# A change to a kernel

A Trainium2 kernel in raw Bass. Each change is traced through the code before it is run; then its result is given, and at the end why.

## The inputs

From the reference program:

~~~python
D_MODEL = 1024
BATCH = 1
SEQ = 256
DEPTH = 2
MEM_LEN = 256
HEAD_DIM = 64
SELF_WIDTH = 3 * D_MODEL // 4
N_MOBA_HEADS = SELF_WIDTH // HEAD_DIM
N_DIFF_HEADS = SELF_WIDTH // (2 * HEAD_DIM)
N_MEM_HEADS = 4
MEM_WIDTH = N_MEM_HEADS * HEAD_DIM
A_IN = 3 * SELF_WIDTH + MEM_WIDTH
B_IN = SELF_WIDTH + MEM_WIDTH
D_FF = 4 * D_MODEL
MOBA_BLOCK = 256
MOBA_TOPK = 3
Q_BLOCK = 128
MOBA_Q_CHUNK = 32
ROPE_THETA = 10000.0
EPS = 1e-6
NEG = -1e30
N_A_LAYERS = DEPTH // 2
N_B_LAYERS = DEPTH - N_A_LAYERS
DEPTH_2 = 1
CHUNK = 64
MIX_WIDTH = D_MODEL
A_WIDTH = MIX_WIDTH // 2
B_WIDTH = MIX_WIDTH - A_WIDTH
A_HEADS = A_WIDTH // HEAD_DIM
B_HEADS = B_WIDTH // HEAD_DIM
KV_LATENT = 128
IDX_HEADS = 4
IDX_DIM = 32
TOPK_MAX = 256
NUM_BUCKETS = 32
MAX_DISTANCE = 128
ROPE_BASE = 10000.0
RMS_EPS = 1e-6
GN_EPS = 1e-5
FFN_HIDDEN = ((-(-(8 * D_MODEL) // 3) + 255) // 256) * 256
IN_WIDTH = sum(IN_SIZES)
IN_OFFSETS = [int(o) for o in np.cumsum(IN_SIZES)[:-1]]
def setup_inputs(seed=0):
    out = dict(first_inputs(seed))
    for name, value in second_inputs(seed + 1).items():
        if name != "x":
            out[name + "_2"] = value
    return out
def setup_inputs(seed=0):
    import zlib
    import numpy as np
    out = dict(_drawn_inputs(seed))
    spreads = {}
    factors = {'a_lambda': 3.282,
     'a_mem_norm': 8.0,
     'kv_norm': 4.868,
     'b_norm_attn': 8.0,
     'b_mem_norm': 8.0,
     'q_norm_w_2': 8.0,
     'k_norm_w_2': 8.0,
     'kv_norm_w_2': 6.984,
     'rel_bias_2': 5.981,
     'ret_gn_w_2': 7.887,
     'ret_gn_b_2': 6.938,
     'norm2_w_2': 4.229}
    for name, (base, spread) in spreads.items():
        noise = np.random.default_rng([zlib.crc32(name.encode()), seed]).standard_normal(out[name].shape)
        drawn = base * np.exp(spread * noise) if base else spread * noise
        out[name] = __import__('jax').numpy.asarray(drawn.astype(out[name].dtype))
    for name, factor in factors.items():
        out[name] = (out[name] * factor).astype(out[name].dtype)
    return out
~~~

## The kernel

This version passes the check below. Parts that the changes do not touch are left out, as marked.

~~~python
from contextlib import ExitStack
import math
import numpy as np
import concourse.bass as bass
from concourse import mybir
F32 = mybir.dt.float32
F32R = mybir.dt.float32r
BF16 = mybir.dt.bfloat16
ACT = mybir.ActivationFunctionType
ALU = mybir.AluOpType
AX_X = mybir.AxisListType.X
P = 128
TOK = 256
NT = TOK // P
D = 1024
KT = D // P
DH = 64
COLS = 512
# ... lines 19 to 24 left out
CHUNKS = DFF // COLS
# ... lines 26 to 42 left out
SMALL = 292
# ... lines 44 to 46 left out
def shape_tables():
    half = DH // 2
    pos = np.arange(TOK, dtype=np.float32)[:, None]
# ... lines 50 to 64 left out
    t = np.arange(TOK, dtype=np.float64)[:, None]
# ... lines 66 to 69 left out
def build(nc, A, out):
# ... lines 71 to 89 left out
    STEPS = []
    count = Step()
    count.t, count.hi, count.chunk, count.s, count.o, count.item, count.resid = 0, 0, 0, 0, 0, 0, 0
    count.rstd, count.rope, count.exp, count.relu2, count.osq, count.ss = 0, 0, 0, 0, 0, 0
    count.decayed, count.w, count.dots = 0, 0, 0
    free = {}
    def add(kind):
        st = Step()
        st.kind = kind
        STEPS.append(st)
        return st
    ctx = ExitStack()
    with ctx:
# ... lines 103 to 106 left out
        raw = sb("raw", [P, RING, UK * COLS])
        whi = sb("whi", [P, RING, UK * COLS], F32R)
        wlo = sb("wlo", [P, RING, UK * COLS], F32R)
        x = sb("x", [P, NT, D])
        set_hi = [sb(f"set{i}_hi", [P, KT, TOK], F32R) for i in range(2)]
        set_lo = [sb(f"set{i}_lo", [P, KT, TOK], F32R) for i in range(2)]
        o_nat = sb("o_nat", [P, NT, D])
        zq = sb("zq", [P, 2, NT, COLS])
        rt = sb("rope_tmp", [P, 2, COLS])
        qk = sb("qk", [P, 24, TOK])
        v = sb("v", [P, NT, SELF])
        e = sb("e", [P, 2, COLS])
        wT = sb("wT", [P, 2, COLS])
        memkv = sb("memkv", [P, 2, COLS])
# ... lines 121 to 133 left out
        selmask = sb("selmask", [P, NT, TOK], BF16)
        stat = sb("stat", [P, STATS])
        newton = sb("newton", [P, 2, 16])
        minus_half = sb("minus_half", [P, 16])
        junk1 = sb("junk1", [P, P], BF16)
        rel8 = sb("rel8", [32, 8])
        mem_nat = o_nat
        hidden = zq[:, 0, :, :]
# ... lines 142 to 153 stand in the diff
        onehot = e[0:32, 0, :]
        biasvec = e[0:8, 1, :]
        grow = [qk[0:len(group) * KT, 23 - i, 0:P] for i, group in enumerate((GAINS[:FIRST], GAINS[FIRST:]))]
        headq = qk[:, 0:16, :].rearrange("p (b c) n -> p b c n", c=2)
        ncol = [0]
        def col(n):
            ncol[0] += n
            assert ncol[0] <= STATS, ncol
            return stat[:, ncol[0] - n:ncol[0]]
        pb = lambda n: ctx.enter_context(nc.psum_tensor(n, [P, COLS], F32))
        Pb = [pb(f"proj{i}") for i in range(2)]
        Tb = [pb(f"turn{i}") for i in range(2)]
        Sb = [pb(f"score{i}") for i in range(2)]
# ... lines 167 to 173 left out
        mul_done = sem("mul_done")
# ... lines 175 to 177 left out
        chunk_evac = sem("chunk_evac")
# ... lines 179 to 199 left out
        qsq_done = sem("qsq_done")
        decayed = sem("decayed")
        yc_done = sem("yc_done")
        ysq_done = sem("ysq_done")
# ... lines 204 to 240 left out
        def multiply(u, lhs, k0, use, bank, start, stop, hold=False, tiles=range(NT)):
            st = add("multiply")
            st.u, st.lhs, st.k0, st.use, st.bank, st.start = u, lhs, k0, use, bank, start
            st.stop, st.freed, st.tiles = stop, [free[bank, t] for t in range(NT)] if start else None, tiles
# ... lines 245 to 251 left out
        def half_around(action, us, h, lhs, use, bank="P"):
            done = multiply_around(action, us[h], lhs, UK * h, use, bank, h == 0, h == 1)
            split(us[h] + AHEAD)
            return done
        def evacuate(u, pieces, scale, slot_free=None, silu=False, bank="P"):
            st = add("evacuate")
            st.u, st.pieces, st.scale, st.chunk = u, pieces, scale, count.chunk
            st.slot_free, st.silu, st.bank = slot_free, silu, bank
            for t in range(NT):
                free[bank, t] = (chunk_evac, 2 * count.chunk + t + 1)
            count.chunk += 1
            return st
        def rope(slot, n, table):
            st = add("rope")
            st.slot, st.n, st.table, st.chunk, st.rope = slot, n, table, count.chunk, count.rope
# ... lines 267 to 293 left out
        def scores(kind, pair, t, q, k, need):
            it = Step()
            it.kind, it.pair, it.t, it.q, it.k, it.need = kind, pair, t, q, k, need
            it.n, it.buf, it.i, it.nm = P * (t + 1), len(ITEMS) % 2, len(ITEMS), col(2)
            it.rs, it.before = col(2), ITEMS[-2] if len(ITEMS) > 1 else None
            if kind == "mem":
                it.n = TOK
            if kind == "diff":
                both = (col(2), col(2)) if t == 0 else ITEMS[-1].both
# ... lines 303 to 331 left out
        def residual(half, bank, u, scale):
            st = add("residual")
            st.half, st.bank, st.u, st.scale, st.r = half, bank, u, scale, count.resid
            count.resid += 2
            for t in range(NT):
                free[bank, t] = (resid_done, st.r + t + 1)
            return st
        def statistics(src, ready, factor=None, kind="plain"):
            st = add("statistics")
            st.src, st.ready, st.n, st.ss, st.rs = src, ready, count.rstd, col(2), col(2)
            st.what, st.factor = kind, factor
            if kind == "final":
                st.ss2, st.r2 = col(2), col(2)
            st.sums = count.ss
            count.ss += 2 if kind == "final" else 1
# ... lines 347 to 360 left out
        def out_units(w, rows=(0, 512)):
            return [unit(w, r, [(c, COLS)]) for r in rows for c in (0, COLS)]
        def mul_chunk_half(us, h, lhs, uses, bank="P", mixed=()):
# ... lines 364 to 386 left out
        ev = evacuate(memA[1], mem_pieces(0), rs_mem)
# ... lines 388 to 403 left out
        ev = evacuate(vm[1], [((0, 256), lambda t: v[:, t, 512:768]), ((256, 512), lambda t: zq[:, 0, t, 0:256])],
# ... lines 405 to 411 left out
        multiply(v0[0], 0, 0, x1[0], "P", True, False, hold=True, tiles=[0])
# ... lines 413 to 415 left out
        multiply(v0[0], 0, 0, x1[0], "P", True, False, hold=True, tiles=[1])
# ... lines 417 to 421 left out
        ev = evacuate(v0[1], [((0, 512), lambda t: v[:, t, 0:512])], rs_x)
# ... lines 423 to 444 left out
            multiply(memB[h], 1, UK * h, mB[h], "P", h == 0, h == 1, hold=True, tiles=[t])
# ... lines 446 to 465 left out
        ev = evacuate(memB[1], mem_pieces(1), rs_mem, slot_free=zfree[1])
# ... lines 467 to 495 left out
        def memory_keys():
            return turn_heads(zq[:, 1], [0, 1], mem_keys, chunk_ready(memB_chunk))[-1]
# ... lines 498 to 500 left out
        def mlp_units(w_up, w_down):
            base = len(UNITS)
            up = lambda j: [unit(w_up, h * UK * P, [(j * COLS, COLS)]) for h in range(2)]
            down = lambda j: [unit(w_down, j * COLS, [(c * COLS, COLS)]) for c in range(2)]
# ... lines 505 to 530 left out
        def mlp_end(base, gain, scale):
# ... lines 532 to 535 left out
            r0 = residual(0, "S", ul, scale)
# ... lines 537 to 540 left out
            return a, residual(1, "O", ul + 1, scale), ul + 1
        sc, base = mlp(A["a_w_up"][0], A["a_w_down"][0], 1, uses_a, r, g_at("a_norm_mlp"))
        a0, r1, last = mlp_end(base, g_at("b_norm_attn"), sc)
# ... lines 544 to 555 left out
        evacuate(q1[1], [((0, 512), lambda t: zq[:, 1, t, :])], rs_b, slot_free=zfree[1])
        r1_ = rope(1, 256, rope1)
        turn_kv = lambda h: turn_operand(x, h, [(g_at("kv_norm"), 0, UK * h)], (resid_done, r1.r + 2), 2 * last + 2)[-1]
        xk = [half_around(lambda: turn_kv(h), q0, h, 1, xb[h], "O") for h in range(2)]
        evacuate(q0[1], [((0, 512), lambda t: zq[:, 0, t, :])], rs_b, slot_free=zfree[0], bank="O")
        r0_ = rope(0, 512, rope1)
        qm_use = half_around(lambda: turn_heads(zq[:, 1], [0, 1, 2, 3], heads(0, 4, 4), rope_ready(r1_.rope))[-1],
# ... lines 563 to 566 left out
        evacuate(k0[1], [((0, 512), lambda t: zq[:, 1, t, :])], rs_b, slot_free=zfree[1])
# ... lines 568 to 570 left out
        q_use = turn_heads(zq[:, 0], [0, 1, 2, 3], heads(0, 0, 4), rope_ready(r0_.rope))[-1]
        zfree[0] = q_use + 1
        memV = (chunk_evac, 2 * memB_chunk + 2)
        mul_chunk_half(kv1, 0, 0, xk, mixed=(m[2], m[3]))
        attend(m[0], memV); attend(m[1], memV); turn_weights(m[2]); turn_weights(m[3])
        k_use = turn_heads(zq[:, 1], [0, 1, 2, 3], pairs(0, 16, 4), rope_ready(r2_.rope))[-1]
# ... lines 577 to 582 left out
        ev = evacuate(kv1[1], [((0, 256), lambda t: zq[:, 0, t, 0:256]), ((256, 512), lambda t: v[:, t, 0:256])],
                      rs_b, slot_free=zfree[0])
        v_first = (chunk_evac, 2 * ev.chunk + 2)
# ... lines 586 to 589 left out
        k2_use = turn_heads(zq[:, 0], [0, 1], pairs(0, 20, 2), rope_ready(r3_.rope))[-1]
# ... lines 591 to 594 left out
        ev = evacuate(v1[1], [((0, 512), lambda t: v[:, t, 256:768])], rs_b)
        v_all = (chunk_evac, 2 * ev.chunk + 2)
# ... lines 597 to 607 left out
        st = add("late_loads")
        st.o, st.e = count.o, ITEMS[-1].exp + 1
        sc, base = mlp(A["b_w_up"][0], A["b_w_down"][0], 0, uses_a, r, g_at("b_norm_mlp"))
        a0, r1, last = mlp_end(base, g_at("norm1_w_2"), sc)
        w = A["w_in_2"][0]
        sm = [unit(w, h * UK * P, [(512, SMALL)]) for h in range(2)]
        at = 512 + SMALL
        kb, qb, vb, qa, gb = (chunk_units(w, [(c, COLS)]) for c in (at + COLS, at, at + 2 * COLS, 0, at + 3 * COLS))
# ... lines 616 to 619 left out
        add("bias_load").u = last
# ... lines 621 to 623 left out
        ev = evacuate(sm[1], [((0, SMALL), lambda t: zs[:, t, :])], rs_2)
        small = add("small_norm")
        small.chunk, small.ss, small.rs = ev.chunk, col(2), col(2)
        mul_chunk_half(kb, 1, 0, xb, "S")
        evacuate(kb[1], [((0, 512), lambda t: zq[:, 1, t, :])], rs_2, slot_free=zfree[1], bank="S")
# ... lines 629 to 637 left out
        evacuate(qb[1], [((0, 512), lambda t: zq[:, 0, t, :])], rs_2, slot_free=zfree[0], bank="O")
        rq = rope(0, 512, rope2)
        def index_scores(t):
            n = P * (t + 1)
            per = COLS // n
            st = add("index_scores")
            st.t, st.n, st.per, st.use, st.banks, st.dots = t, n, per, sn_use, [], count.dots
            st.m8, st.ind = col(8), col(4)
            for b in range(4 // per):
                count.dots += 1
                st.banks.append(s_use((dots_done, count.dots)))
            return st
        def retention_scores(p, after):
            st = add("retention_scores")
            st.p, st.use, st.banks, st.after = p, max(kb_use, qb_use), [], after
            for a in range(2):
                count.decayed += 1
                st.banks.append(s_use((decayed, count.decayed)))
        def retention_out(p):
            st = add("retention_out")
            st.p, st.need = p, vr_need
            st.o, st.o_free = o_use()
            return o_full, st.o + 1
        def idx_item(p, t):
            return scores("idx", p, t, p, qk[:, Q_KA, :], max(ka_use, qa_use))
        def select(ix, first, last):
            st = add("select")
            st.st, st.rounds = ix, (first, last)
# ... lines 666 to 668 left out
            multiply(us[h], 0, UK * h, use[h], "P", h == 0, h == 1, hold=True, tiles=[t])
# ... lines 670 to 672 left out
        kava.use, kava.s, kava.ss, kava.rs = sn_use, s_use((kava_done, 1)), col(2), col(2)
# ... lines 674 to 678 left out
        i1 = index_scores(1)
        kb_use = turn_heads(zq[:, 1], [0, 1, 2, 3], heads(0, 4, 4), rope_ready(rk.rope))[-1]
        zfree[1] = kb_use + 1
        step("index_sum", i1)
        tile(vb, 1, 0, xb)
        select(i0, 0, 4)
# ... lines 685 to 687 left out
        ev = evacuate(vb[1], [((0, 512), lambda t: v[:, t, 0:512])], rs_2)
        vr_need = (chunk_evac, 2 * ev.chunk + 2)
        qb_use = turn_heads(zq[:, 0], [0, 1, 2, 3], pairs(0, Q_QB, 4), rope_ready(rq.rope))[-1]
# ... lines 691 to 693 left out
        r = retention_out(0)
        retention_scores(1, r)
        select(i0, 4, 8)
        tile(qa, 0, 1, xb)
        split(qa[0] + AHEAD)
        r = retention_out(1)
        retention_scores(2, r)
        ka_use = turn_heads(sn[:, :, 0, :].rearrange("p t n -> p t n"), [0], pairs(0, Q_KA, 1),
                            lambda t: (ka_done, t + 1))[-1]
# ... lines 703 to 718 stand in the diff
        split(gb[0] + AHEAD)
        tile(gb, 1, 0, xb)
        qa_use = turn_heads(zq[:, 0], [0, 1, 2, 3], heads(0, 0, 4), lambda t: (qn_done, t + 1))[-1]
        zfree[0] = qa_use + 1
        st = add("gain_load")
        st.free = zfree[0]
        step("group_scale", group)
        tile(gb, 1, 1, xb)
# ... lines 727 to 729 left out
        evacuate(gb[1], [((0, 512), lambda t: zq[:, 1, t, :])], rs_2, slot_free=zfree[1], silu=True)
        group.gate = (chunk_evac, 2 * count.chunk)
        turn_weights(d[0]); turn_weights(d[1])
        d += [idx_item(2, 0), idx_item(3, 0)]
        step("group_gate", group)
# ... lines 735 to 737 left out
        o2 = turn_operand(o_nat, 1, [(None, 1, UK)], (ob_done, 2), 0)[-1]
# ... lines 739 to 741 left out
        multiply(ua, 1, UK, o2, "P", True, False, hold=True, tiles=[0])
# ... lines 743 to 745 left out
        multiply(ua, 1, UK, o2, "P", True, False, hold=True, tiles=[1])
        mix(d[6]); mix(d[7]); turn_weights(d[6]); turn_weights(d[7])
        split(ua + AHEAD)
        multiply(ub, 1, UK, o2, "S", True, False, hold=True, tiles=[0])
        attend(d[6], va_need)
        o_a = attend(d[7], va_need)
        o1 = turn_operand(o_nat, 0, [(None, 1, 0)], (o_evac, o_a), 0)[-1]
        multiply(ub, 1, UK, o2, "S", True, False, hold=True, tiles=[1])
# ... lines 754 to 779 left out
        st = add("ffn")
        st.base, st.uset, st.hset, st.t0, st.hi0 = fbase, 1, 0, count.t, count.hi
        st.relu0, st.rs = count.relu2, rs_f
        st.freed = {b: [free[b, t] for t in range(NT)] for b in "PSO"}
        st = add("store")
        st.u, st.rs, st.r = len(UNITS) - 1, rs_f, count.resid
# ... lines 786 to 802 left out
        def _(sp):
# ... lines 804 to 810 left out
            def load_mlp(base, w_up, w_down):
                with sp.Fori(0, CHUNKS - 1) as j:
                    for c in range(4):
# ... lines 814 to 817 left out
                        for i in range(2):
                            if c < 2:
                                rows = (c * UK + 2 * i) * P
                                src = w_up[rows:rows + 2 * P, bass.ds(j * COLS + COLS, COLS)]
                            else:
                                src = w_down[bass.ds(j * COLS + 2 * i * P, 2 * P), (c - 2) * COLS:(c - 1) * COLS]
# ... lines 824 to 841 left out
            def load_gains(group):
                names = (GAINS[:FIRST], GAINS[FIRST:])[group]
                for i, g in enumerate(names):
                    g_ap = A[g] if len(A[g].shape) == 1 else A[g][0]
                    sp.dma_start(grow[group][i * KT:(i + 1) * KT, :], g_ap.rearrange("(k p) -> k p", p=P))\
                      .then_inc(gains_landed[group], 16)
            def load_constants():
# ... lines 849 to 852 left out
                sp.dma_start(rt[:, 0, 0:256], A["a_lambda"][0].rearrange("a d -> (a d)").partition_broadcast(P))\
# ... lines 854 to 865 left out
            def load_memory(h):
                cols = slice(h * COLS, (h + 1) * COLS)
# ... lines 868 to 887 left out
            last = STEPS[-1]
            for i, (half, t) in enumerate((c, t) for c in range(2) for t in range(NT)):
                sp.wait_ge(resid_done, last.r + i + 1)
                sp.dma_start(out_rows[:, t, half * COLS:(half + 1) * COLS], x[:, t, half * COLS:(half + 1) * COLS])\
# ... lines 892 to 894 left out
        def _(pool):
# ... lines 896 to 900 left out
            def inverse_rms(dst, ss, n, eps=EPS):
                width = dst.shape[1]
                var, r2 = newton[:, 0, 0:width], newton[:, 1, 0:width]
                behind(pool.tensor_scalar(var, ss, 1.0 / n, eps, ALU.mult, ALU.add))
# ... lines 905 to 910 left out
            def inverse_of_sums(dst, ss, n, eps=EPS):
                sums[0] += 1
                pool.wait_ge(sum_done, sums[0])
                inverse_rms(dst, ss, n, eps).then_inc(inverse_done, 1)
            def do_rope(st):
                nh = st.n // DH
                for t in range(NT):
                    pool.wait_ge(chunk_evac, 2 * (st.chunk - 1) + t + 1)
                    if st.rope or t:
                        pool.wait_ge(rope_done, 2 * st.rope + t)
                    z = zq[:, st.slot, t, 0:st.n].rearrange("p (h d) -> p h d", d=DH)
                    zh = zq[:, st.slot, t, 0:st.n].rearrange("p (h x d) -> p h x d", x=2, d=DH // 2)
                    t1 = rt[:, 0, 0:st.n].rearrange("p (h d) -> p h d", d=DH)
                    t2 = rt[:, 1, 0:st.n].rearrange("p (h x d) -> p h x d", x=2, d=DH // 2)
                    cos = st.table[:, t, 0:64].unsqueeze(1).broadcast_to([P, nh, DH])
                    pool.tensor_tensor(t1, z, cos, ALU.mult)
                    for i in range(2):
                        sin = st.table[:, t, 64 + 32 * i:96 + 32 * i].unsqueeze(1).broadcast_to([P, nh, DH // 2])
                        last = pool.tensor_tensor(t2[:, :, i, :], zh[:, :, 1 - i, :], sin, ALU.mult)
                    behind(last)
                    pool.tensor_tensor(zq[:, st.slot, t, 0:st.n], rt[:, 0, 0:st.n], rt[:, 1, 0:st.n], ALU.add)\
                        .then_inc(rope_done, 1)
            for st in STEPS:
# ... lines 934 to 958 left out
                elif st.kind == "statistics":
                    pool.wait_ge(ss_done, st.sums + 1)
                    ins = inverse_rms(st.rs, st.ss, D)
                    if st.what == "square":
                        behind(ins)
                        ins = pool.tensor_tensor(st.rs, st.rs, st.rs, ALU.mult)
                    ins.then_inc(rstd_done, 1)
                    if st.what == "final":
                        pool.wait_ge(ss_done, st.sums + 2)
                        behind(inverse_rms(st.r2, st.ss2, D))
                        pool.tensor_tensor(st.rs, st.rs, st.r2, ALU.mult).then_inc(rstd_done, 1)
                elif st.kind == "diff_norm":
                    pool.wait_ge(osq_done, st.items[1].osq)
                    inverse_rms(st.ors, st.oss, P).then_inc(inverse_done, 1)
                elif st.kind == "late_loads":
# ... lines 974 to 1002 stand in the diff
            def split_hi(u):
                if u >= N_UNITS:
                    return
                act.wait_ge(landed[slot[u]], 32 * fills[u])
                if prev[u] is not None:
                    act.wait_ge(mul_done, 2 * prev[u] + 2)
                act.activation(shaped(whi, u), shaped(raw, u), ACT.Copy).then_inc(hi_done, 1)
            def split_hi_loop(u, j, j0, per):
# ... lines 1011 to 1013 left out
            def mlp_chunk(st, j, peel, last=False):
# ... lines 1015 to 1021 left out
                if last:
                    hidden_hi(st, j + 1, 0, 2)
                one(u0 + 3)
            def relu(multiplied, bank=Pb):
                for t in range(NT):
                    act.wait_ge(mul_done, multiplied + (t + 1))
                    act.activation(hidden[:, t, :], bank[t][:], ACT.Relu).then_inc(relu_done, 1)
# ... lines 1029 to 1036 left out
            def hidden_hi(st, j, k0, per):
                for b in range(2):
                    act.wait_ge(t_full, j * 2 + (st.t0 + b + 1))
                    k = k0 + per * b
                    act.activation(set_hi[st.uset][:, k:k + per, :], Tb[(st.t0 + b) % 2][:, 0:per * TOK], ACT.Copy)\
                       .then_inc(t_hi, 1)
            def silu(st, multiplied, bank=Pb):
                for t in range(NT):
                    act.wait_ge(mul_done, multiplied + (t + 1))
                    act.activation(zq[:, 1, t, 0:FCHUNK], bank[t][:, 0:FCHUNK], ACT.Silu, scale=st.rs.rs[:, t:t + 1])\
                       .then_inc(silu_done, 1)
            def biases(h):
                return bass.AP(bias_dram.tensor, h * 512, [[1, P], [512, 4], [1, TOK]])
            banks = {"P": Pb, "S": Sb, "O": Ob}
            for st in STEPS:
# ... lines 1052 to 1057 left out
                elif st.kind == "statistics":
# ... lines 1059 to 1061 left out
                    for r, ss in enumerate([st.ss, st.ss2] if st.what == "final" else [st.ss]):
                        if r:
                            act.wait_ge(x_normed, 1)
                        for t in range(NT):
                            ins = act.activation(junk[:, t, :], st.src[:, t, :], ACT.Square, accum_out=ss[:, t:t + 1])
                        ins.then_inc(ss_done, 1)
                elif st.kind == "turn_operand":
                    for b in range(2):
# ... lines 1070 to 1073 left out
                        for g, s, k0 in st.gains:
# ... lines 1075 to 1077 left out
                            else:
                                kk = 4 * st.half + 2 * b
                                act.wait_ge(gain_cols, 1 if g < FIRST * KT else 3)
                                for i in range(2):
                                    ins = act.activation(set_hi[s][:, k + i, :], Tb[n % 2][:, i * TOK:(i + 1) * TOK],
                                                         ACT.Copy, scale=gcol[:, g + kk + i:g + kk + i + 1])
                        ins.then_inc(t_hi, 1)
                elif st.kind == "evacuate":
                    act.wait_ge(rstd_done, st.scale.n_done)
                    for t in range(NT):
# ... lines 1088 to 1090 left out
                        for i, ((a, b), dst) in enumerate(st.pieces):
                            ins = act.activation(dst(t), banks[st.bank][t][:, a:b], ACT.Silu if st.silu else ACT.Copy,
                                                 scale=st.scale.rs[:, t:t + 1])
                        ins.then_inc(chunk_evac, 1)
# ... lines 1095 to 1112 left out
                elif st.kind == "scores":
# ... lines 1114 to 1119 left out
                    for c in range(2):
                        dst = e[:, it.buf, c * it.n:(c + 1) * it.n]
                        src = Sb[it.s % 2][:, c * it.n:(c + 1) * it.n]
                        ins = act.activation(dst, src, ACT.Exp, bias=it.nm[:, c:c + 1], scale=SCALE,
                                             accum_out=it.rs[:, c:c + 1])
                    ins.then_inc(exp_done, 1)
                elif st.kind == "attend":
                    it = st.it
                    if it.kind == "diff":
# ... lines 1129 to 1131 left out
                        act.activation(junk1[:], Ob[it.o % 2][:, 0:P], ACT.Square, accum_out=it.oss).then_inc(osq_done, 1)
# ... lines 1133 to 1140 left out
                    act.wait_ge(t_full, st.free)
                    for i, g in enumerate(("ret_gn_w_2", "ret_gn_b_2")):
                        act.dma_start(gn[:, i, :], A[g][0].partition_broadcast(P)).then_inc(gn_landed, 16)
                elif st.kind == "index_scores":
                    for b in range(4 // st.per):
                        s = st.banks[b][0]
                        act.wait_ge(s_full, s + 1)
                        if st.t == 1 and b == 0:
                            act.wait_ge(dots_used, 1)
# ... lines 1150 to 1155 stand in the diff
                    for t in range(NT):
                        act.activation(sn[:, t, 1, 0:DH], Sb[s % 2][:, t * P:t * P + DH], ACT.Copy)
                        ins = act.activation(v[:, t, 512:512 + DH], Sb[s % 2][:, t * P + DH:t * P + P], ACT.Copy)
                    ins.then_inc(kava_done, 1)
                elif st.kind == "mlp":
                    relu(2 * (st.base + 1), Ob)
                    mlp_chunk(st, 0, 0)
                    with act.Fori(1, CHUNKS - 2) as j:
                        mlp_chunk(st, j, 1)
                    mlp_chunk(st, CHUNKS - 2, CHUNKS - 2, last=True)
                elif st.kind == "ffn":
                    act.wait_ge(rstd_done, st.rs.n_done)
# ... lines 1168 to 1174 left out
        def _(pe):
# ... lines 1176 to 1192 left out
            banks = {"P": Pb, "S": Sb, "O": Ob}
            def turn_gains(group):
                n = (FIRST, len(GAINS) - FIRST)[group] * KT
                pe.wait_ge(gains_landed[group], 16 * (n // KT))
                if group:
                    pe.wait_ge(gain_cols, 1)
                pe.transpose(Sb[gain_s[group] % 2][:, 0:n], grow[group], ident[0:n, 0:n]).then_inc(s_full, 1)
# ... lines 1200 to 1207 left out
            def mlp_chunk(st, j, peel, first, last=False):
# ... lines 1209 to 1222 left out
                for c, b in enumerate("SO"):
                    u = u0 + 2 + c
                    pe.wait_ge(lo_done, at(u + 1, 4))
                    for t in range(NT):
                        if first:
                            wait(st.freed[b][t])
                        half_unit(u, t, st.uset, UK, banks[b][t], first, False)
                    if last and c == 0:
# ... lines 1231 to 1240 left out
            def ffn_down(st, u, k0, first, last, between=None):
                wh, wl = shaped(whi, u), shaped(wlo, u)
                for c, b in enumerate("SO"):
                    for t in range(NT):
                        if first:
                            wait(st.freed[b][t])
                        for k in range(2):
                            cs = slice(c * COLS, (c + 1) * COLS)
                            ins = products(banks[b][t][:], set_hi[st.uset][:, k0 + k, tok(t)],
                                           set_lo[st.uset][:, k0 + k, tok(t)],
                                           wh[:, k, cs], wl[:, k, cs], first and k == 0, last and k == 1)
                        if last or c == 1:
# ... lines 1253 to 1278 left out
            for st in STEPS:
# ... lines 1280 to 1295 left out
                elif st.kind == "multiply":
                    wait_turned(st.use)
                    pe.wait_ge(lo_done, st.u + 1)
                    for t in st.tiles:
                        if st.start:
                            wait(st.freed[t])
                        half_unit(st.u, t, st.lhs, st.k0, banks[st.bank][t], st.start, st.stop)
# ... lines 1303 to 1311 left out
                elif st.kind == "scores":
# ... lines 1313 to 1318 left out
                    S = Sb[it.s % 2]
# ... lines 1320 to 1344 left out
                elif st.kind == "attend":
# ... lines 1346 to 1350 left out
                    O = Ob[it.o % 2]
# ... lines 1352 to 1372 left out
                elif st.kind == "index_scores":
                    wait_turned(st.use)
                    for b, (s, freed) in enumerate(st.banks):
# ... lines 1376 to 1389 left out
                elif st.kind == "retention_scores":
                    wait_turned(st.use)
                    for a, (s, freed) in enumerate(st.banks):
                        wait(freed)
                        n = TOK - a * P
                        for c in range(2):
                            ins = pe.matmul(Sb[s % 2][:, c * n:(c + 1) * n], headq[:, 4 + st.p, c, tok(a)],
                                            qk[:, Q_QB + st.p, a * P:TOK], start=True, stop=True)
                        ins.then_inc(s_full, 1)
                elif st.kind == "retention_out":
# ... lines 1400 to 1402 left out
                    for t in range(NT):
                        for c in range(2):
                            h = 2 * st.p + c
                            for a in range(t + 1):
                                n = TOK - a * P
                                wt = rt[:, a, c * n + (t - a) * P:c * n + (t - a + 1) * P]
# ... lines 1409 to 1421 left out
        def _(dve):
# ... lines 1423 to 1436 left out
            def relu2(st, j, bank=Pb):
                for t in range(NT):
                    dve.wait_ge(relu_done, j * 2 + (st.relu0 + t + 1))
                    dve.tensor_tensor(hidden[:, t, :], hidden[:, t, :], bank[t][:], ALU.mult).then_inc(relu2_done, 1)
            def gated(st, j, bank=Pb):
                for t in range(NT):
                    dve.wait_ge(silu_done, j * 2 + (t + 1))
                    dve.tensor_tensor(hidden[:, t, 0:FCHUNK], zq[:, 1, t, 0:FCHUNK], bank[t][:, FCHUNK:2 * FCHUNK],
                                      ALU.mult).then_inc(relu2_done, 1)
            def hidden_lo(st, j, k0, per):
                for b in range(2):
                    dve.wait_ge(t_hi, j * 2 + (st.hi0 + b + 1))
                    ks = slice(k0 + per * b, k0 + per * b + per)
                    dve.tensor_tensor(set_lo[st.uset][:, ks, :], Tb[(st.t0 + b) % 2][:, 0:per * TOK]
                                      .rearrange("p (k n) -> p k n", k=per), set_hi[st.uset][:, ks, :],
                                      ALU.subtract).then_inc(t_evac[(st.t0 + b) % 2], 1)
            def mlp_chunk(st, j, peel, last=False):
# ... lines 1454 to 1460 left out
                if last:
# ... lines 1462 to 1472 left out
            heads_view = lambda ap, n=8: ap.rearrange("p (h d) -> p h d", h=n)
            spread = lambda ap, n: ap.unsqueeze(2).broadcast_to([P, ap.shape[1], n])
            for st in STEPS:
# ... lines 1476 to 1479 left out
                elif st.kind == "constants":
# ... lines 1481 to 1491 left out
                    dve.tensor_reduce(lam[:, 0:2], lamprod, AX_X, ALU.add).then_inc(lam_sum, 1)
# ... lines 1493 to 1520 left out
                elif st.kind == "statistics":
                    if st.what == "final":
# ... lines 1523 to 1525 left out
                        for t in range(NT):
                            ins = dve.scalar_tensor_tensor(out=x[:, t, :], in0=x[:, t, :], scalar=st.rs[:, t:t + 1],
                                                           in1=fgb, op0=ALU.mult, op1=ALU.mult)
                        ins.then_inc(x_normed, 1)
                elif st.kind == "scores":
                    it = st.it
                    dve.wait_ge(s_full, it.s + 1)
                    S = Sb[it.s % 2][:, 0:2 * it.n].rearrange("p (c n) -> p c n", c=2)
                    behind(dve.tensor_reduce(it.nm, S, AX_X, ALU.max))
                    dve.tensor_scalar(it.nm, it.nm, -SCALE, None, ALU.mult)\
                       .then_inc(nmax_done, 1)
                elif st.kind == "mix":
                    it = st.it
                    dve.wait_ge(exp_done, it.exp + 1)
                    ins = dve.reciprocal(it.rs, it.rs)
                    if it.kind == "diff":
                        behind(ins)
                        behind(dve.tensor_tensor(it.rs[:, 1:2], it.rs[:, 1:2], lam[:, 4:5], ALU.mult))
                        e0, e1 = e[:, it.buf, 0:it.n], e[:, it.buf, it.n:2 * it.n]
                        behind(dve.tensor_scalar(e1, e1, it.rs[:, 1:2], None, ALU.mult))
                        ins = dve.scalar_tensor_tensor(out=e0, in0=e0, scalar=it.rs[:, 0:1], in1=e1,
                                                       op0=ALU.mult, op1=ALU.subtract)
                    ins.then_inc(w_done, 1)
                elif st.kind == "attend":
                    it = st.it
                    O = Ob[it.o % 2][:, 0:P]
                    at = it.pair * P + (SELF if it.kind == "mem" else 0)
                    dst = o_nat[:, it.t, at:at + P]
                    if it.kind != "diff":
                        dve.wait_ge(o_full, it.o + 1)
                        dve.wait_ge(w_done, it.w)
                        dve.tensor_tensor(heads_view(dst, 2), heads_view(O, 2), spread(it.rs, DH), ALU.mult)\
                           .then_inc(o_evac, 1)
                elif st.kind == "diff_norm":
                    wait_inverse()
                    for it in st.items:
                        dve.scalar_tensor_tensor(out=o_nat[:, it.t, it.pair * P:(it.pair + 1) * P],
                                                 in0=Ob[it.o % 2][:, 0:P], scalar=it.ors, in1=subln[:],
                                                 op0=ALU.mult, op1=ALU.mult).then_inc(o_evac, 1)
                elif st.kind == "residual":
                    if st.scale is not None:
                        dve.wait_ge(rstd_done, st.scale.n_done)
                    for t in range(NT):
                        dve.wait_ge(mul_done, 2 * st.u + t + 1)
                        xs = x[:, t, st.half * COLS:(st.half + 1) * COLS]
                        if st.scale is None:
                            ins = dve.tensor_tensor(xs, xs, bank_of[st.bank][t][:], ALU.add)
                        else:
                            ins = dve.scalar_tensor_tensor(out=xs, in0=bank_of[st.bank][t][:],
                                                           scalar=st.scale.rs[:, t:t + 1], in1=xs,
                                                           op0=ALU.mult, op1=ALU.add)
                        ins.then_inc(resid_done, 1)
                elif st.kind == "mlp":
                    relu2(st, 0, Ob)
                    mlp_chunk(st, 0, 0)
                    with dve.Fori(1, CHUNKS - 2) as j:
                        mlp_chunk(st, j, 1)
                    mlp_chunk(st, CHUNKS - 2, CHUNKS - 2, last=True)
# ... lines 1584 to 1590 stand in the diff
                    for t in range(NT):
                        z = heads_view(zq[:, 0, t, :])
                        dve.tensor_tensor(z, z, spread(st.st.rs[:, 8 * t:8 * t + 8], DH), ALU.mult).then_inc(qn_done, 1)
                elif st.kind == "small_norm":
                    for t in range(NT):
                        dve.wait_ge(chunk_evac, 2 * st.chunk + t + 1)
                        c = zs[:, t, 0:P]
                        ins = dve.tensor_tensor_reduce(sn[:, t, 2, :], c, c, 1.0, 0.0, ALU.mult, ALU.add,
                                                       st.ss[:, t:t + 1])
# ... lines 1600 to 1606 left out
                    for t in range(NT):
                        dve.scalar_tensor_tensor(out=sn[:, t, 2, :], in0=zs[:, t, 0:P], scalar=st.rs[:, t:t + 1],
                                                 in1=kvn[:], op0=ALU.mult, op1=ALU.mult).then_inc(sn_done, 1)
                elif st.kind == "shared_key_sum":
                    dve.wait_ge(kava_done, 1)
                    for t in range(NT):
                        ka = sn[:, t, 1, 0:DH]
                        ins = dve.tensor_tensor_reduce(sn[:, t, 2, 0:DH], ka, ka, 1.0, 0.0, ALU.mult, ALU.add,
                                                       st.st.ss[:, t:t + 1])
                    ins.then_inc(sum_done, 1)
                elif st.kind == "shared_key_norm":
                    kv = st.st
                    wait_inverse()
                    for t in range(NT):
                        for c in range(2):
                            ins = dve.scalar_tensor_tensor(out=sn[:, t, 0, c * DH:(c + 1) * DH], in0=sn[:, t, 1, 0:DH],
                                                           scalar=kv.rs[:, t:t + 1], in1=qkn[:, 0, :],
                                                           op0=ALU.mult, op1=ALU.mult)
                        ins.then_inc(ka_done, 1)
                elif st.kind == "index_sum":
                    ix = st.st
                    t, n = ix.t, ix.n
                    behind(dve.tensor_scalar(ix.ind, zs[:, t, 2 * P + 32:SMALL], IDX_W_SCALE, None, ALU.mult))
                    dve.wait_ge(dots_done, ix.dots + len(ix.banks))
                    sc = score[t]
# ... lines 1632 to 1640 left out
                elif st.kind == "select":
                    ix = st.st
                    t, n = ix.t, ix.n
                    bufs = [score[t], work[:, 0:n]]
# ... lines 1645 to 1650 left out
                elif st.kind == "retention_scores":
                    for a, (s, _) in enumerate(st.banks):
                        dve.wait_ge(s_full, s + 1)
                        n = TOK - a * P
                        dve.wait_ge(*st.after)
                        for c in range(2):
                            h = 2 * st.p + c
                            o = c * n
                            dst, src = rt[:, a, o:o + n], Sb[s % 2][:, o:o + n]
# ... lines 1660 to 1666 left out
                elif st.kind == "retention_out":
                    dve.wait_ge(o_full, st.o + 1)
                    for t in range(NT):
                        at = 512 + st.p * P
                        ins = dve.tensor_tensor(heads_view(o_nat[:, t, at:at + P], 2),
                                                heads_view(Ob[st.o % 2][:, tok(t)], 2),
                                                spread(dec[:, t, 2 * st.p:2 * st.p + 2], DH), ALU.mult)
                    ins.then_inc(o_evac, 1)
                elif st.kind == "group_center":
                    dve.wait_ge(o_evac, st.o)
                    for t in range(NT):
                        y, mu = heads_view(o_nat[:, t, 512:1024]), st.mu[:, 8 * t:8 * t + 8]
                        behind(dve.tensor_reduce(mu, y, AX_X, ALU.add))
                        behind(dve.tensor_scalar(mu, mu, 1.0 / DH, None, ALU.mult))
                        dve.tensor_tensor(y, y, spread(mu, DH), ALU.subtract).then_inc(yc_done, 1)
                elif st.kind == "group_sum":
                    group = st.st
                    for t in range(NT):
                        dve.wait_ge(ysq_done, t + 1)
                        ins = dve.tensor_reduce(group.va[:, 8 * t:8 * t + 8], heads_view(rt[:, t, :]), AX_X, ALU.add)
                    ins.then_inc(sum_done, 1)
                elif st.kind == "group_scale":
                    group = st.st
                    wait_inverse()
                    for t in range(NT):
                        y = heads_view(o_nat[:, t, 512:1024])
                        dve.tensor_tensor(y, y, spread(group.rs[:, 8 * t:8 * t + 8], DH), ALU.mult).then_inc(yn_done, 1)
# ... lines 1694 to 1703 stand in the diff
                    ffn_chunk(st, 0, 0)
                    with dve.Fori(1, FCHUNKS - 2) as j:
                        ffn_chunk(st, j, 1)
                    ffn_chunk(st, FCHUNKS - 2, FCHUNKS - 2)
                    hidden_lo(st, FCHUNKS - 1, 2, 1)
                elif st.kind == "store":
                    dve.wait_ge(rstd_done, st.rs.n_done)
                    for i, (c, t) in enumerate((c, t) for c in range(2) for t in range(NT)):
                        dve.wait_ge(mul_done, 2 * st.u + i + 1)
                        xs = x[:, t, c * COLS:(c + 1) * COLS]
                        dve.scalar_tensor_tensor(out=xs, in0=bank_of["SO"[c]][t][:], scalar=st.rs.rs[:, t:t + 1],
                                                 in1=xs, op0=ALU.mult, op1=ALU.add).then_inc(resid_done, 1)
def kernel(**inputs):
# ... lines 1717 to 1724 left out
    out = nc.dram_tensor("out_0", (1, TOK, D), F32, kind="ExternalOutput").ap()
    build(nc, aps, out)
    return run_bass_kernel_spmd(nc, [arrays], core_ids=[0]).results[0]["out_0"]
~~~

## The check

Each version is built for the chip and then run in the instruction-level simulator with its race detector on. The run must end, and the outputs must be finite and agree with the reference within bounds. A version can fail by a data race, a semaphore race, a deadlock, NaN or inf, wrong values, a read of memory that it has not written, or a refusal by the build. The simulator fills memory that was never written with NaN and refuses most reads of bytes that still belong to an earlier tile.

## Change 1, to the kernel above

~~~diff
--- before.py
+++ after.py
@@ -142,12 +142,13 @@
         zs = o_nat[:, 0, 0:2 * SMALL].rearrange("p (t n) -> p t n", t=2)
         sn = o_nat[:, 1, 0:768].rearrange("p (t b n) -> p t b n", t=2, b=3)
         relu_dots = wT[:, :, :].rearrange("p a b -> p (a b)").rearrange("p (h n) -> p h n", h=4)
-        score = [o_nat[:, 0, SMALL + 4:SMALL + 4 + P], o_nat[:, 0, 0:TOK]]
+        score = [o_nat[:, 0, SMALL + 4:SMALL + 4 + P], e[:, 1, COLS - TOK:COLS]]
         work = wT[:, 1, COLS - TOK:COLS]
         btoep = [memkv[:, :, :].rearrange("p a b -> p (a b)").rearrange("p (h n) -> p h n", h=4),
                  set_lo[1][:, 0:4, :].bitcast(F32)]
         fgb = qk[:, 16:20, :].rearrange("p a b -> p (a b)")
         gn = zq[:, 0, :, :]
+        query_sq = zq[:, 1, :, :]
         junk = wT[:, :, :].rearrange("p a b -> p (a b)").bitcast(BF16).rearrange("p (t n) -> p t n", t=NT)
         lamrow = rt[:, 0, 0:256].rearrange("p (a b d) -> p a b d", a=2, b=2)
         lamprod = rt[:, 0, 256:384].rearrange("p (a d) -> p a d", a=2)
@@ -703,16 +704,17 @@
         tile(qa, 1, 0, xb)
         r = retention_out(2)
         retention_scores(3, r)
-        select(i1, 0, 8)
+        select(i1, 0, 4)
         tile(qa, 1, 1, xb)
         split(qa[1] + AHEAD)
         ev = evacuate(qa[1], [((0, 512), lambda t: zq[:, 0, t, :])], rs_2, slot_free=zfree[0])
         qn = add("query_norm")
         qn.chunk, qn.ss, qn.rs = ev.chunk, col(16), col(16)
-        qn.after = retention_out(3)
+        last = retention_out(3)
+        group = add("group_center")
+        group.o, group.mu, group.va, group.rs = last[1], col(16), col(16), col(16)
+        select(i1, 4, 8)
         step("query_scale", qn)
-        group = add("group_center")
-        group.o, group.mu, group.va, group.rs = qn.after[1], col(16), col(16), col(16)
         tile(gb, 0, 0, xb)
         step("group_sum", group)
         tile(gb, 0, 1, xb)
@@ -974,29 +976,20 @@
                     pool.wait_ge(o_evac, st.o)
                     pool.memset(qk[:, 0:16, :], 0.0).then_inc(heads_zeroed, 1)
                 elif st.kind == "query_norm":
-                    pool.wait_ge(*st.after)
-                    for t in range(NT):
-                        pool.wait_ge(chunk_evac, 2 * st.chunk + t + 1)
-                        pool.tensor_tensor(rt[:, t, :], zq[:, 0, t, :], zq[:, 0, t, :], ALU.mult).then_inc(qsq_done, 1)
                     inverse_of_sums(st.rs, st.ss, DH)
                 elif st.kind == "small_norm":
                     inverse_of_sums(st.rs, st.ss, P)
                 elif st.kind == "shared_key_sum":
                     inverse_of_sums(st.st.rs, st.st.ss, DH)
-                elif st.kind == "group_center":
-                    for t in range(NT):
-                        pool.wait_ge(yc_done, t + 1)
-                        y = o_nat[:, t, 512:1024]
-                        pool.tensor_tensor(rt[:, t, :], y, y, ALU.mult).then_inc(ysq_done, 1)
                 elif st.kind == "group_sum":
                     inverse_of_sums(st.st.rs, st.st.va, DH, GN_EPS)
                 elif st.kind == "group_gate":
                     y = o_nat[:, 0, 512:1024]
                     pool.wait_ge(yn_done, 1)
-                    pool.wait_ge(*st.st.gate)
                     pool.wait_ge(gn_landed, 32)
                     behind(pool.tensor_tensor(y, y, gn[:, 0, :], ALU.mult))
                     behind(pool.tensor_tensor(y, y, gn[:, 1, :], ALU.add))
+                    pool.wait_ge(*st.st.gate)
                     pool.tensor_tensor(y, y, zq[:, 1, 0, :], ALU.mult).then_inc(ob_done, 1)
         @block.scalar
         def _(act):
@@ -1150,6 +1143,14 @@
                         act.activation(relu_dots[:, b * st.per:(b + 1) * st.per, 0:st.n],
                                        Sb[s % 2][:, 0:st.per * st.n].rearrange("p (h n) -> p h n", h=st.per),
                                        ACT.Relu, scale=IDX_SCALE).then_inc(dots_done, 1)
+                elif st.kind == "query_norm":
+                    for t in range(NT):
+                        act.wait_ge(chunk_evac, 2 * st.chunk + t + 1)
+                        act.activation(query_sq[:, t, :], zq[:, 0, t, :], ACT.Square).then_inc(qsq_done, 1)
+                elif st.kind == "group_center":
+                    for t in range(NT):
+                        act.wait_ge(yc_done, t + 1)
+                        act.activation(rt[:, t, :], o_nat[:, t, 512:1024], ACT.Square).then_inc(ysq_done, 1)
                 elif st.kind == "shared_kv":
                     s = st.s[0]
                     act.wait_ge(s_full, s + 1)
@@ -1584,7 +1585,7 @@
                 elif st.kind == "query_norm":
                     for t in range(NT):
                         dve.wait_ge(qsq_done, t + 1)
-                        ins = dve.tensor_reduce(st.ss[:, 8 * t:8 * t + 8], heads_view(rt[:, t, :]), AX_X, ALU.add)
+                        ins = dve.tensor_reduce(st.ss[:, 8 * t:8 * t + 8], heads_view(query_sq[:, t, :]), AX_X, ALU.add)
                     ins.then_inc(sum_done, 1)
                 elif st.kind == "query_scale":
                     wait_inverse()
@@ -1694,10 +1695,10 @@
                 elif st.kind == "group_gate":
                     y = o_nat[:, 1, 512:1024]
                     dve.wait_ge(yn_done, 2)
-                    dve.wait_ge(*st.st.gate)
                     dve.wait_ge(gn_landed, 32)
                     behind(dve.tensor_tensor(y, y, gn[:, 0, :], ALU.mult))
                     behind(dve.tensor_tensor(y, y, gn[:, 1, :], ALU.add))
+                    dve.wait_ge(*st.st.gate)
                     dve.tensor_tensor(y, y, zq[:, 1, 1, :], ALU.mult).then_inc(ob_done, 1)
                 elif st.kind == "ffn":
                     gated(st, 0, Ob)
~~~

### Trace

1. Hunks in order.
 - Hunk 1: `score[1]` moves from `o_nat[:, 0, 0:TOK]` to `e[:, 1, 256:512]`, and `query_sq = zq[:, 1, :, :]` is a new name.
 - Hunk 2: `select(i1, 0, 8)` becomes (0,4) and (4,8). `group_center` moves ahead of the second half and of `query_scale`. `qn.after` goes and `last` is bound.
 - Hunk 3: Pool loses both squarings with their waits (`st.after`, `chunk_evac`, `yc_done`), and its `gate` wait moves down.
 - Hunk 4: ACT gains both squarings, into `query_sq` and `rt`, incrementing `qsq_done` and `ysq_done`.
 - Hunk 5: the DVE reduce reads `query_sq`.
 - Hunk 6: the DVE `gate` wait moves down.

2. Is `e[:, 1, 256:512]` free when `index_sum` of i1 writes it? Earlier users are the diff items and `biasvec = e[0:8, 1, :]`. The diff items ended two whole MLPs earlier. The bias vector goes through `bias_dram`. `biases(h)`, which reads that DRAM, is defined in the ACT block, and `add("bias_load")` stands before `index_scores(1)`. `index_sum` executes `dve.wait_ge(dots_done, ix.dots + len(ix.banks))`, and `dots_done` comes from ACT relus queued after that load. If ACT waits for the bias store before reading it back, the DVE write is behind the store's read of `e`. The lines of the store and its wait are left out, so this link is not seen in full. No printed line contradicts it.

3. Does any `exp` write those bytes while `select(i1, 4, 8)` still uses them? The `idx` items with t = 0 have `it.n = 128`. Their two writes cover `e[:, buf, 0:128]` and `[128:256]`, so on buffer 1 they stop at 256, where the score begins. Items with t = 1 have n = 256 and cover 0:512. Their `exp` takes `bias=it.nm`, which DVE produces in its own `scores` step (`then_inc(nmax_done, 1)`). That step is later in the DVE queue than both selects. VectorE is strict FIFO by the Trainium skill's TensorE page, and the value consumed is itself DVE output, so the `exp` follows the select.

4. Does the split of `select` lose state? Rounds 0..3 run, then 4..7 over `bufs = [score[t], work[:, 0:n]]`, n = 256. The i0 selection is already issued as (0,4) and (4,8), so the step accepts resumption after four rounds. `work` is `wT[:, 1, 256:512]`. i0's last rounds precede i1's first. Between i1's halves stand `tile(qa, 1, 1)`, a split, `evacuate`, `query_norm`, `retention_out(3)` and `group_center`. These write `zq`, PSUM, `o_nat`, `rt` and `stat`, never `wT` or `e`. `turn_weights(d[0])` comes later, behind an `exp` that needs a later DVE maximum. The state survives.

5. Who last used `zq[:, 1]` before ACT writes `query_sq`? Slot 1 held kb, roped by Pool in place and then transposed by PE in `kb_use = turn_heads(zq[:, 1], ...)`. ACT's new branch waits only on its own `chunk_evac`. However, the preceding `evacuate(qa[1], ...)` on ACT reads the qa product, which rests on PE multiplies issued after the kb turn. It also carries `slot_free=zfree[0]`, the qb turn, also after kb. By the Trainium skill's TensorE page MATMULs (a transpose is one) start and complete in program order, so the kb reads ended before that evacuation. The rope write preceded them through `rope_ready`. The write is ordered.

6. Who overwrites `query_sq` next? `evacuate(gb[1], ..., slot_free=zfree[1], silu=True)` writes `zq[:, 1, t, :]` on ACT, and `zfree[1]` still means the kb turn. The DVE reduces read `query_sq`, so does ACT learn that they finished? ACT's queue between them holds, among others: square t=0, t=1; then `group_center`: `act.wait_ge(yc_done, t + 1)` for 1 and 2; and only later the evacuation. On DVE, `query_norm` (two reduces, the second with `sum_done`) precedes `group_center`, whose subtraction increments `yc_done`. There are also `behind(...)` reductions in between. So `yc_done >= 1` arrives only after both reduces. The moved `group_center` supplies this edge.

7. Is `rt` free for ACT's `rt[:, t, :]`? Until `retention_out(3)` it holds the decayed weights that PE reads as `wt`. Removed was `pool.wait_ge(*st.after)`, that is `o_full`. Now DVE `group_center` waits `o_evac` at `st.o` = `last[1]`, incremented by DVE after `dve.wait_ge(o_full, st.o + 1)`. Then `yc_done` releases ACT. The PE reads are over. DVE's `group_sum` reads `rt` after `ysq_done`, the same count as before.

8. `query_scale` overwrites `zq[:, 0]` in place. ACT's squares read it; `qsq_done` 1 and 2 are both awaited by DVE before the reduces, so both reads are over. Evacuation before scaling is also implied, since ACT passes `chunk_evac` itself. Pool's `inverse_of_sums` waits `sum_done`, and the order of sums on DVE stays query then group, so the numbering of `sums[0]` and `wait_inverse` still agrees.

9. Can it deadlock? ACT stalls at `yc_done` until DVE passes `query_norm` (needing ACT's earlier squares), `retention_out(3)` and `group_center`. PE's `retention_out(3)` precedes `tile(gb, 0, 0)`. The qa splits it sits behind were issued earlier, and the decayed weights are earlier DVE work. `select(i1, 4, 8)` sits after `group_center` on DVE and needs nothing new. No printed edge points back to ACT after its stall.

10. Moved gate waits: the two operations now ahead of it touch only `y` and `gn`. `gn` is guarded by `gn_landed` 32, and `gain_load` first waits `t_full` at `zfree[0]`, the qa turn. `y` is guarded by `yn_done` (1 for Pool, 2 for DVE), and ACT's squaring read of `y` lies behind `ysq_done` before `group_sum` and the scale. `zq[:, 1, t, :]` is still read only after `gate`, the gb evacuation. Nothing else leaned on the earlier position in the printed lines.

11. Does binding `last` in `build` harm a later use? Printed uses (`2 * last + 2`, `add("bias_load").u = last`) run before it. `select` and the Pool and SP code have their own locals. Lines 754 to 779 are left out, so a late use there cannot be excluded. `qn.after` has no remaining printed reader. `ACT.Square` SBUF to SBUF in fp32 is already used, and Pool's chain simply skips `group_center`.

12. Weighing: the riskiest new access is `query_sq` in `zq[:, 1]`, closed in front by the qa evacuation's dependence on later PE work and behind by `act.wait_ge(yc_done, t + 1)`. The residual doubt is the unseen bias store that shares `e`, which would show as a race. The forecast is a pass.

Verdict before the run: it passes the check (chance of passing: 86 in 100).

### Result

The version passed the check.

## Why change 1 passed

A near version failed with a data race:

~~~text
PsumBankConflict: PSUM bank conflict (core 0): Activation READ(proj0) and the earlier PE WRITE(proj0) both use PSUM bank 0, partitions 0-31, and nothing orders them: the earlier instruction is PE instruction #3269 and engine Activation is only synchronized with PE instructions through #3251.
Prior Instruction I-5377 :  PE Matmult out=[dt.float32@proj0_set:[[512, 128], [1, 512]]] in=[dt.float32r@whi_set+5632:[[8192, 128], [1, 512]], dt.float32r@set0_lo_set+768:[[2048, 128], [1, 128]]] start_tensor_calc=False stop_tensor_calc=False tile_size=(128, 128) tile_position=(0, 0)  update:S[mul_done]++1
[cut]
~~~

From that version to this one:

~~~diff
--- before.py
+++ after.py
@@ -710,5 +710,5 @@
         ev = evacuate(qa[1], [((0, 512), lambda t: zq[:, 0, t, :])], rs_2, slot_free=zfree[0])
         qn = add("query_norm")
-        qn.ev, qn.ss, qn.rs = ev, col(16), col(16)
+        qn.chunk, qn.ss, qn.rs = ev.chunk, col(16), col(16)
         last = retention_out(3)
         group = add("group_center")
@@ -1145,8 +1145,7 @@
                                        ACT.Relu, scale=IDX_SCALE).then_inc(dots_done, 1)
                 elif st.kind == "query_norm":
-                    act.wait_ge(chunk_evac, 2 * st.ev.chunk + 2)
-                    for t in range(NT):
-                        act.activation(query_sq[:, t, :], banks[st.ev.bank][t][:], ACT.Square,
-                                       scale=st.ev.scale.rs[:, t:t + 1]).then_inc(qsq_done, 1)
+                    for t in range(NT):
+                        act.wait_ge(chunk_evac, 2 * st.chunk + t + 1)
+                        act.activation(query_sq[:, t, :], zq[:, 0, t, :], ACT.Square).then_inc(qsq_done, 1)
                 elif st.kind == "group_center":
                     for t in range(NT):
~~~

The easiest place to break is the input of ACT's new squaring. `evacuate` hands bank `t` back with `free[bank, t] = (chunk_evac, 2 * count.chunk + t + 1)`, so once that increment fires PE may refill it; `tile(gb, 0, 0, xb)` soon does. The rule is the code's: no ACT read of the bank may come after the increment that frees it. Here `query_norm` reads `zq[:, 0, t, :]`, the SBUF copy, so the evacuation's own activation is its last bank read.

The near version read `banks[st.ev.bank][t][:]` after waiting for `2 * st.ev.chunk + 2`, which is one past the count that frees tile 0. The message shows Activation READ(proj0) against PE WRITE(proj0) #3269, with ACT synchronized only through #3251. It cuts off ACT's instruction, but the re-read is the only ACT read of that bank that the passing version drops, so the pair is this re-read and a product of `tile(gb, 0, 0, xb)`; by `start_tensor_calc=False` it is not the first product of that tile. The Trainium skill's PSUM page too calls access to the same bank and quadrant by two engines at the same time a hardware error.

The SBUF output is guarded as well: ACT's later gb evacuation into `zq[:, 1]` queues behind `act.wait_ge(yc_done, t + 1)`, and DVE increments `yc_done` only after both reductions.

The trace in hindsight. The forecast was right. Steps 6 and 8 decided it: step 6 orders the overwrite of `query_sq` behind `yc_done`, and step 8 puts the squares' source in `zq[:, 0]` behind `chunk_evac`. The trace did not note that leaving PSUM alone is what keeps bank P free for PE.

Step 4 is false in "These write `zq`, PSUM, `o_nat`, `rt` and `stat`": the split among those steps also writes `whi` (`act.activation(shaped(whi, u), ...)`). Its conclusion about `wT` and `e` is unaffected.

Step 2 is incomplete in "Earlier users are the diff items and `biasvec = e[0:8, 1, :]`": the `exp` of the mem items, with `it.n = TOK`, and of the causal items writes `e[:, it.buf, ...]` too. They also lie behind DVE's own `dve.wait_ge(o_full, it.o + 1)` in `attend`, so its conclusion stands.

Step 11 is wrong in "`ACT.Square` SBUF to SBUF in fp32 is already used": the printed earlier squares write the BF16 tiles `junk` and `junk1`, and the second reads PSUM. The pass shows that the fp32 form is accepted.

Step 2 rested on left-out lines for the bias store, and step 11 on left-out lines for `last`. The pass settles both doubts for the simulator.

To carry over. When a squaring or reduction is moved to the engine that evacuates PSUM, check whether it reads the SBUF copy or re-reads the bank. A re-read after the evacuation's increment races the next matmul into that bank unless a wait of PE before that matmul, such as the one on the bank's release count, also covers it.
